# A change to a kernel

A Trainium2 kernel in Tile. Each change is traced through the code before it is run; then its result is given, and at the end why.

## The inputs

From the reference program:

~~~python
D_MODEL = 2048
BATCH = 1
SEQ = 256
DEPTH = 2
GRID_W = 64
N_MIXERS = 2
HEAD_DIM = 128
A_HEADS = 16
A_KV_HEADS = 4
ROPE_THETA = 10000.0
A_Q_BLOCK = 128
A_QKV_WIDTH = (A_HEADS + 2 * A_KV_HEADS) * HEAD_DIM
B_GROUPS = ((128, 1), (512, 4), (2048, 16))
B_HEADS_PER_GROUP = 8
B_Q_BLOCK = 64
B_WIDTH = len(B_GROUPS) * B_HEADS_PER_GROUP * HEAD_DIM
B_QKV_WIDTH = 3 * B_WIDTH
REL_BUCKETS = 32
REL_MAX_DISTANCE = 1024
D_FF = 5632
CONV_WIDTH = 3
EPS = 1e-6
NEG_INF = -1e30
N_A_LAYERS = (DEPTH + 1) // 2
N_B_LAYERS = DEPTH // 2
kernel_name = "hybrid_axial_gqa_dilated_convffn_encoder"
_drawn_inputs = setup_inputs
def setup_inputs(seed: int = 0) -> dict:
    key = jax.random.key(seed)
    ks = jax.random.split(key, 16)
    f32 = jnp.float32
    nrm = lambda k, shape, sc: jax.random.normal(k, shape, f32) * sc
    return {
        "x": jax.random.normal(ks[0], (BATCH, SEQ, D_MODEL), f32),
        "a_w_qkv": nrm(ks[1], (N_A_LAYERS, D_MODEL, A_QKV_WIDTH), D_MODEL ** -0.5),
        "a_w_o": nrm(ks[2], (N_A_LAYERS, A_HEADS * HEAD_DIM, D_MODEL), (A_HEADS * HEAD_DIM) ** -0.5),
        "a_q_gain": 1.0 + nrm(ks[3], (N_A_LAYERS, HEAD_DIM), 0.02),
        "a_k_gain": 1.0 + nrm(ks[4], (N_A_LAYERS, HEAD_DIM), 0.02),
        "b_w_qkv": nrm(ks[5], (N_B_LAYERS, D_MODEL, B_QKV_WIDTH), D_MODEL ** -0.5),
        "b_w_o": nrm(ks[6], (N_B_LAYERS, B_WIDTH, D_MODEL), B_WIDTH ** -0.5),
        "rel_bias": nrm(ks[7], (REL_BUCKETS, len(B_GROUPS) * B_HEADS_PER_GROUP), 0.5),
        "mix_norm": 1.0 + nrm(ks[8], (DEPTH, D_MODEL), 0.02),
        "ffn_norm": 1.0 + nrm(ks[9], (DEPTH, D_MODEL), 0.02),
        "w_up": nrm(ks[10], (DEPTH, D_MODEL, 2 * D_FF), D_MODEL ** -0.5),
        "conv_w": nrm(ks[11], (DEPTH, CONV_WIDTH, 2 * D_FF), CONV_WIDTH ** -0.5),
        "conv_b": nrm(ks[12], (DEPTH, 2 * D_FF), 0.01),
        "w_down": nrm(ks[13], (DEPTH, D_FF, D_MODEL), D_FF ** -0.5),
        "final_norm": 1.0 + nrm(ks[14], (D_MODEL,), 0.02),
    }
def setup_inputs(seed=0):
    import zlib
    import numpy as np
    out = dict(_drawn_inputs(seed))
    spreads = {}
    factors = {'a_q_gain': 8.0,
     'a_k_gain': 8.0,
     'mix_norm': 8.0,
     'conv_b': 5.507,
     'final_norm': 21.625,
     'ffn_norm': 4.929,
     'rel_bias': 3.565}
    for name, (base, spread) in spreads.items():
        noise = np.random.default_rng([zlib.crc32(name.encode()), seed]).standard_normal(out[name].shape)
        drawn = base * np.exp(spread * noise) if base else spread * noise
        out[name] = __import__('jax').numpy.asarray(drawn.astype(out[name].dtype))
    for name, factor in factors.items():
        out[name] = (out[name] * factor).astype(out[name].dtype)
    return out
~~~

## The kernel

This version passes the check below. Parts that the changes do not touch are left out, as marked.

~~~python
from contextlib import ExitStack
from functools import partial
import concourse.bass as bass
import concourse.tile as tile
from concourse import mybir
from concourse._compat import with_exitstack
F32 = mybir.dt.float32
F32R = mybir.dt.float32r
AF = mybir.ActivationFunctionType
ALU = mybir.AluOpType
AX = mybir.AxisListType
P = 128
D = 2048
NT = 256
NKT = D // P
EPS = 1e-6
NPAIR = 11
NROW = 32 * NPAIR
HALVES = ((0, 6), (6, 11))
SCALE = 128.0 ** -0.5
NRAW, NHL = 4, 4
AHEAD = 60
UP = 2, 4, 6, 8
MIX = (0, 1), (0, 2), (1, 1), (1, 2)
MIX_ORDER = (1, 0), (2, 0), (3, 0), (1, 1), (2, 1), (0, None), (3, 1)
EVEN = range(0, 16, 2)
UP_ORDER = (1, 0), (2, 0), (3, 0), (0, None), (1, 1), (2, 1), (3, 1)
NWARM = 11
QC = [(q, c) for q in range(4) for c in range(4)]
BY_POOL, BY_ACT, BY_DVE = QC[:7], QC[7:13], QC[13:]
@with_exitstack
def tile_encoder(ctx: ExitStack, tc: tile.TileContext, x, xT, w_a, w_ao, q_gain, k_gain, w_b, w_bo,
                 rel_bias, gains, w_up, conv, w_down, final_norm, rope, ident_c, onehot, out):
    nc = tc.nc
    PS = bass.MemoryType.PSUM
    cpool = ctx.enter_context(tc.tile_pool(name="cpool", bufs=1))
    hpool = ctx.enter_context(tc.tile_pool(name="hpool", bufs=1))
    spool = ctx.enter_context(tc.tile_pool(name="spool", bufs=1))
    small = ctx.enter_context(tc.tile_pool(name="small", bufs=2))
    accp = ctx.enter_context(tc.tile_pool(name="accp", bufs=4, space=PS))
    psp = ctx.enter_context(tc.tile_pool(name="psp", bufs=4, space=PS))
    dpool = ctx.enter_context(tc.tile_pool(name="dpool", bufs=1, space=bass.MemoryType.DRAM))
    ident = cpool.tile([P, P], F32, name="ident")
    gain = cpool.tile([P, 4, NKT], F32, name="gain")
    nhalf = cpool.tile([P, 8], F32, name="nhalf")
    act0 = cpool.tile([P, 8], F32, name="act0")
    nc.gpsimd.memset(nhalf, -0.5)
    nc.scalar.dma_start(gain, gains)
    nc.scalar.activation(act0, nhalf, AF.Copy)
    nc.gpsimd.dma_start(ident, ident_c)
    h = hpool.tile([P, 2, D], F32, name="h")
    small.tile([P, 8], F32, name="space", bufs=1)
    uid = [0]
    def nm(s):
        uid[0] += 1
        return f"{s}_{uid[0]}"
    def ps_tile():
        return psp.tile([P, 512], F32, tag="ps", name=nm("ps"))
    turn = [0]
    def copy(o, i):
        turn[0] ^= 1
        if turn[0]:
            nc.scalar.activation(o, i, AF.Copy)
        else:
            nc.vector.tensor_copy(o, i)
    pending, spare, beside = [], [], []
    def start(gen):
        if next(gen, StopIteration) is not StopIteration:
            pending.append(gen)
    def step(mid=False):
        if mid:
            beside[:] = [g for g in beside if next(g, StopIteration) is not StopIteration]
            return
        while pending:
            if next(pending[0], StopIteration) is not StopIteration:
                return
            pending.pop(0)
        if spare and next(spare[0], StopIteration) is StopIteration:
            spare.pop(0)
    def drain(keep=0):
        while len(pending) > keep or beside:
            step(True)
            if len(pending) > keep:
                step()
    extra, count = [None], [0]
    def raw_tile():
        count[0] += 1
        if extra[0] and count[0] % 3 == 0:
            pool, tags = extra[0]
            tags.append(tags.pop(0))
            return pool.tile([P, 2, 512], F32, tag=tags[0], name=nm("raw"), bufs=2 if len(tags) == 1 else 1)
        return spool.tile([P, 2, 512], F32, tag="raw", name=nm("raw"), bufs=NRAW)
    newest, evac = [None], [None]
    def of_m(x, m):
        return x[m] if isinstance(x, tuple) else x[:, m * P:(m + 1) * P]
    def feed(accs, lhs, kg, wap, first, last, by_m=False, pieces=1, mid=None, begun=()):
        raws, w = [], 2048 // pieces
        for i in range(max(pieces, 2)):
            if pieces < 4 or i % 2 == 0:
                raws.append(raw_tile())
            w = min(w, 1024)
            r = raws[-1].rearrange("p a c -> p (a c)")
            k = i % 2 if pieces == 4 else 0
            nc.sync.dma_start(r[:, k * w:(k + 1) * w], wap[:, i * w:(i + 1) * w])
            if mid is not None:
                mid(i)
        def mms(order):
            for m, kt in order:
                (wh, wl), j = hls[kt // 2], kt % 2
                xh, xl = lhs[4 * kg + kt][:2]
                st, sp = first and kt == 0 and m not in begun, last and kt == 3
                xh, xl = of_m(xh, m), of_m(xl, m)
                nc.tensor.matmul(accs[m], xh, wh[:, j, :], start=st, stop=False)
                nc.tensor.matmul(accs[m], xh, wl[:, j, :], start=False, stop=False)
                nc.tensor.matmul(accs[m], xl, wh[:, j, :], start=False, stop=sp)
        hls = []
        for s in range(2):
            wh = spool.tile([P, 2, 512], F32R, tag="wh", name=nm("wh"), bufs=NHL)
            wl = spool.tile([P, 2, 512], F32R, tag="wl", name=nm("wl"), bufs=NHL)
            r = raws[s]
            with tc.high_priority(offset=AHEAD):
                for i in range(max(pieces // 2, 1)):
                    c = slice(i, i + 1) if pieces == 4 else slice(0, 2)
                    nc.scalar.activation(wh[:, c], r[:, c], AF.Copy)
                    newest[0] = nc.vector.tensor_tensor(wl[:, c], r[:, c], wh[:, c].bitcast(F32), ALU.subtract)
            hls.append((wh, wl))
            if not by_m:
                for kt in (2 * s, 2 * s + 1):
                    mms([(m, kt) for m in range(2)])
                    step(kt % 2 == 0)
        if by_m:
            mms([(m, kt) for m in range(2) for kt in range(4)])
    def new_acc():
        return [accp.tile([P, 512], F32, tag="acc", name=nm("acc")) for _ in range(2)]
    def project(w, n, lhs, kgs, by_m=False):
        accs = new_acc()
        for i, kg in enumerate(kgs):
            end = i == len(kgs) - 1
            feed(accs, lhs, kg, w[n, kg], i == 0, end, by_m and end)
        return accs
    def fast_unit(acc, pick, wap0, wap1, begun, end, spot):
        def load(wap, i):
            r = raw_tile()
            nc.sync.dma_start(r.rearrange("p a c -> p (a c)"), wap[:, i * 1024:(i + 1) * 1024])
            return r
# ... lines 146 to 148 left out
        for i, (q, r) in enumerate(((1, b11), (2, b21), (3, b22), (5, t1), (7, b12), (6, t2), (4, t4))):
            wh = spool.tile([P, 2, 512], F32R, tag="wh", name=nm("wh"), bufs=NHL)
            wl = spool.tile([P, 2, 512], F32R, tag="wl", name=nm("wl"), bufs=NHL)
# ... lines 152 to 157 left out
            for j in range(2):
                st = q not in begun and j == 0
                sp = q in end and j == 1
                a, b = (x[j] if isinstance(x, tuple) else x[:, j] for x in (xh, xl))
                nc.tensor.matmul(acc[q], a, wh[:, j], start=st, stop=False)
                nc.tensor.matmul(acc[q], a, wl[:, j], start=False, stop=False)
                nc.tensor.matmul(acc[q], b, wh[:, j], start=False, stop=sp)
            begun.add(q)
            if spot is not None:
                step(i % 2 == 0)
    def fold(acc, n0, n1, one, two):
        def hs(m, n):
            return h[:, m, n * 512:(n + 1) * 512]
# ... lines 171 to 185 left out
    def pair(wd, ns, lhs, order, spot, folds, post, hurry=0, ready=None):
        (a2, a4), (a3, a8) = new_acc(), new_acc()
        acc, begun = {2: a2, 3: a3, 4: a4, 8: a8}, set()
        sides = [a2, a4], [a3, a8]
        fasts = [kg for kg, side in order if side is None]
        added = []
        def finish(side):
            add_residual(sides[side], ns[side])
            added.append(side)
        def closing():
            yield from fold(acc, *ns, *folds())
            for side in range(2 if post else 0):
                yield
                while side not in added:
                    yield
                post(ns[side])
        for i, (kg, side) in enumerate(order):
            while ready is not None and kg not in ready:
                step()
            if side is None:
                if kg == fasts[0]:
                    while beside:
                        step(True)
                    while ready is not None and "u" not in ready:
                        step()
                    acc.update({q: ps_tile() for q in (1, 5, 6, 7)})
                later = {s for _, s in order[i + 1:]}
                end = [q for q, s in ((1, None), (5, None), (6, None), (7, None), (2, 0), (4, 0), (3, 1))
                       if not later & {None, s}]
                fast_unit(acc, lhs[-1 - kg], wd[ns[0], kg], wd[ns[1], kg], begun, end, spot)
                if kg == fasts[-1]:
                    beside.append(closing())
                    if 0 not in later:
                        finish(0)
                continue
            mine = ((2, 4), (3, 8))[side]
            end = not any(s in (side, None) for _, s in order[i + 1:])
            feed(sides[side], lhs, kg, wd[ns[side], kg], not begun.issuperset(mine), end,
                 begun=[m for m in range(2) if mine[m] in begun])
            begun.update(mine)
            for _ in range(hurry):
                if pending:
                    step()
            if end:
                finish(side)
    def project_last(w, n, lhs, kgs, first_done, last_done):
# ... lines 232 to 235 left out
        for kg in kgs[-2:]:
            hls = []
            for i in range(2):
                raw = raw_tile()
                wh, wl = (spool.tile([P, 2, 512], F32R, tag=t, name=nm(t), bufs=NHL) for t in ("wh", "wl"))
# ... lines 241 to 246 left out
        def mms(o, m, cols, kg, hls, first, last):
            for kt in range(4):
                (wh, wl), j = hls[kt // 2], kt % 2
                xh, xl = lhs[4 * kg + kt][:2]
                xh, xl = of_m(xh, m), of_m(xl, m)
                nc.tensor.matmul(o, xh, wh[:, j, cols], start=first and kt == 0, stop=False)
                nc.tensor.matmul(o, xh, wl[:, j, cols], start=False, stop=False)
                nc.tensor.matmul(o, xl, wh[:, j, cols], start=False, stop=last and kt == 3)
# ... lines 255 to 282 left out
    def split_in_order(hi, lo, src):
        tc.keep_in_program_order(nc.scalar.activation(hi, src, AF.Copy))
        tc.keep_in_program_order(nc.vector.tensor_tensor(lo, src, hi.bitcast(F32), ALU.subtract))
    def split(hi, lo, src):
        if lo is None:
            copy(hi, src)
            return
        nc.scalar.activation(hi, src, AF.Copy)
        nc.vector.tensor_tensor(lo, src, hi.bitcast(F32), ALU.subtract)
    def split_scaled(hi, lo, src, sc):
        nc.scalar.activation(hi, src, AF.Copy, scale=sc)
        if lo is None:
            return
        nc.vector.scalar_tensor_tensor(lo, src, sc, hi.bitcast(F32), ALU.mult, ALU.subtract)
    def mm3(o, lhsT, rhs, ls, rs, start, stop):
        (lh, ll), (rh, rl) = lhsT, rhs
        if ll is None:
            nc.tensor.matmul(o, lh[ls], rh[rs], start=start, stop=stop)
            return
        nc.tensor.matmul(o, lh[ls], rh[rs], start=start, stop=False)
        nc.tensor.matmul(o, lh[ls], rl[rs], start=False, stop=False)
        nc.tensor.matmul(o, ll[ls], rh[rs], start=False, stop=stop)
    def pair_tile(pool, shape, tag, bufs=1, whole=False):
        if whole:
            return pool.tile(shape, F32, tag=tag + "h", name=nm(tag), bufs=bufs), None
        return tuple(pool.tile(shape, F32R, tag=tag + c, name=nm(tag + c), bufs=bufs) for c in "hl")
    def new_hT(kt):
        t = hpool.tile([P, 2 * NT], F32R, tag=f"x{kt}", name=nm("xh"))
        return t[:, :NT], t[:, NT:], t
    def pair_slot(kt, shape, dt=F32, name="pr"):
        return hpool.tile(shape, dt, tag=f"a{kt // 2}", name=nm(name))
    def new_slots(kts):
        slots = {}
        for kt in kts[::2]:
            t = slots["t", kt] = pair_slot(kt, [P, 4, NT], F32R, "a")
            for j in range(2):
                slots[kt + j] = t[:, 2 * j], t[:, 2 * j + 1]
        return slots
    def sumsq_cols(ss, n, junk):
        for m in range(2):
            nc.scalar.activation(junk(), h[:, m, n * 512:(n + 1) * 512], AF.Square,
                                 accum_out=ss[:, m, n:n + 1])
    def quad_tile(pool, tag, bufs=1):
        return pool.tile([P, 4, 8, 32], F32, tag=tag, name=nm("quad"), bufs=bufs)
    def wide_tile(pool, tag, bufs=1):
        return pool.tile([P, 8, P], F32, tag=tag, name=nm("wide"), bufs=bufs)
    def quad_T(quad, at, src):
        nc.vector.transpose(quad[:, :, at, :], src.rearrange("p (x c t) -> p c x t", c=4, t=32))
    def quad_move(o, quad, qcs=QC):
        for q, c in qcs:
            nc.gpsimd.tensor_copy(o[32 * c:32 * c + 32, :, 32 * q:32 * q + 32],
                                  quad[32 * q:32 * q + 32, c])
    def block_T(o, s, b, g):
        rows, cols = slice(32 * g, 32 * g + 32), slice(32 * b, 32 * b + 32)
        nc.vector.transpose(o[cols].rearrange("p a (m t) -> p a m t", m=2)[:, :, :, rows],
                            s[rows].rearrange("p m (a c) -> p a m c", c=P)[:, :, :, cols])
    next_space = [None]
    def quad_place(o, quad, which, pool):
        for i in which:
            q, c = QC[i]
            dst, src = o[32 * c:32 * c + 32, :, 32 * q:32 * q + 32], quad[32 * q:32 * q + 32, c]
            if i in pool:
                nc.gpsimd.tensor_copy(dst, src)
            else:
                nc.scalar.activation(dst, src, AF.Copy)
    def late_transpose(hT, n, g, pool, tag, new_quad):
        def put(kt, src):
            hT[kt] = new_hT(kt)
            split_scaled(*hT[kt][:2], src, gain[:, g, kt:kt + 1])
# ... lines 352 to 384 left out
    def rsqrt_mean(dst, ss, n, eps=EPS):
        w = ss.shape[-1]
        ms = small.tile([P, w], F32, tag="ms", name=nm("ms"))
        nc.vector.tensor_scalar(ms, ss, 1.0 / n, eps, op0=ALU.mult, op1=ALU.add)
        nc.gpsimd.tensor_tensor(dst, ms, nhalf[:, :w], ALU.pow)
    warm = spool.tile([P, 2, 512], F32R, tag="wl", name="warm", bufs=NHL)
    nc.vector.memset(warm[:, 0, :].bitcast(F32), 0.0)
    wps = ps_tile()
    for _ in range(NWARM):
        nc.tensor.matmul(wps, warm[:, 0, :P], warm[:, 0, :], start=True, stop=True)
    def finish_rstd(ss):
        tot = small.tile([P, 2], F32, tag="tot", name=nm("tot"))
        nc.vector.tensor_reduce(tot, ss, axis=AX.X, op=ALU.add)
        rstd = small.tile([P, 2], F32, tag="rstd", name=nm("rstd"))
        rsqrt_mean(rstd, tot, D)
        return rstd
    def add_residual(accs, n):
        for m in range(2):
            hs = h[:, m, n * 512:(n + 1) * 512]
            nc.vector.tensor_tensor(hs, accs[m], hs, ALU.add)
    def new_ss():
        return small.tile([P, 2, 4], F32, tag="ss", name=nm("ss"))
    def junk_of(pool):
        return lambda: pool.tile([P, 512], F32, tag="junk", name=nm("junk"))
    def load_taps(l):
        cr = spool.tile([P, 3, P], F32, tag="cr", name=nm("cr"), bufs=1)
        cw = spool.tile([P, NROW], F32, tag="cw", name=nm("cw"), bufs=1)
# ... lines 412 to 414 left out
        def turn():
            yield
            t = ps_tile()
            for a in range(3):
                w = min(P, NROW - a * P)
                nc.tensor.transpose(t[:, a * P:a * P + w], cr[:w, a, :], ident[:w, :w])
            nc.vector.tensor_copy(cw, t[:, :NROW])
        return cw, turn()
    def evac_scaled(pool, accs, rstd, bufs=2):
        o = pool.tile([P, 2, 512], F32, tag="stg", name=nm("stg"), bufs=bufs)
        for m in range(2):
            evac[0] = nc.scalar.activation(o[:, m, :], accs[m], AF.Copy, scale=rstd[:, m:m + 1])
        return o
    def sums_begun(lhs, kg, r, st, wait=0):
        for _ in range(wait):
# ... lines 430 to 443 left out
    def sums_made(lhs, kg, at, st, picks):
        own = [pair_slot(at + 2 * i, [P, 4, 2, P], F32R, "s") for i in range(2)]
        split_in_order(*own, st.rearrange("p i (j t) -> p i j t", j=2))
        pick = {q: tuple(tuple(lhs[4 * kg + b + j][i][:, m * P:(m + 1) * P] for j in range(2)) for i in range(2))
                for q, b, m in ((1, 0, 0), (2, 2, 0), (4, 2, 1))}
        for q, i in ((5, 0), (6, 1), (7, 2), (3, 3)):
            pick[q] = own[0][:, i], own[1][:, i]
        picks[kg] = pick
    def sums(lhs, kg, at, r, st, picks):
        yield from sums_begun(lhs, kg, r, st)
        sums_made(lhs, kg, at, st, picks)
    def up_pair(w, ns, lhs, order, picks, junk, fold_tile, first_done):
        (a2, a4), (a3, a8) = new_acc(), new_acc()
        acc, begun = {2: a2, 3: a3, 4: a4, 8: a8}, set()
        sides = (a2, a4), (a3, a8)
        tt = nc.vector.tensor_tensor
        for i, (kg, side) in enumerate(order):
            later = {s for _, s in order[i + 1:]}
            if side is None:
                acc.update({q: ps_tile() for q in (1, 5, 6, 7)})
                end = [q for q, s in ((1, None), (5, None), (6, None), (7, None), (2, 0), (4, 0), (3, 1))
                       if not later & {None, s}]
                fast_unit(acc, picks[kg], w[ns[0], kg], w[ns[1], kg], begun, end, None)
            else:
                mine = ((2, 4), (3, 8))[side]
                feed(sides[side], lhs, kg, w[ns[side], kg], not begun.issuperset(mine),
                     not later & {side, None}, begun=[m for m in range(2) if mine[m] in begun])
                begun.update(mine)
            if 0 in begun or not begun >= {1, 2} or later & {0, None}:
                continue
            begun.add(0)
            a, t = junk(), fold_tile()
            v, w_ = t[:, 0], t[:, 1]
# ... lines 477 to 488 left out
    def ffn(l, hT, ss_in, cw, g_next, last, side=None):
        with tc.tile_pool(name=nm("fpool"), bufs=1) as fp:
            junk = junk_of(fp)
            next_space[0] = fp, ("quad", 2), ("cv", 1)
            quad_tile(fp, "quad", 2)
            wide_tile(fp, "cv")
            fp.tile([P, 6, 2, P], F32R, tag="sx", name=nm("sx"), bufs=2)
            drain(1)
            step()
            rstd = finish_rstd(ss_in)
            part = small.tile([P, 2], F32, tag="part", name=nm("part"), bufs=1)
            hTn, ss = {}, new_ss()
            fins = []
            def fin(c0, c1):
                return fins[c0 // 512][:, c0 % 512:(c1 - 1) % 512 + 1]
            def load_fin():
                for n in range(4):
                    fins.append(hpool.tile([P, 512], F32, tag=f"x{n}", name=nm("fin")))
                    nc.gpsimd.dma_start(fins[n], final_norm[n * 512:(n + 1) * 512].partition_broadcast(P))
            def tap(n, j, i):
                k = 16 * n + 4 * (0, 2, 1, 3)[i] + j
                return cw[:, k:k + 1]
            def u_tile(i):
                return fp.tile([P, 4 * 2 * 129], F32, tag=f"u{i}", name=nm("u"))
            us = []
            def spot(i):
                return u_tile(i)[:, :1024].rearrange("p (a c) -> p a c", a=2)
            def folds():
                return [fp.tile([P, 2, 512], F32, tag=t, name=nm("fold")) for t in ("stg", "st")]
            def st_tile():
                return fp.tile([P, 2, 512], F32, tag="st", name=nm("fold"))
            def new_us():
                us[:] = [u_tile(i).rearrange("p (j m t) -> p j m t", j=4, m=2) for i in range(3)]
                for u in us:
                    nc.gpsimd.memset(u[:, :, 0, P:], 0.0)
            def halves(v):
                return v.rearrange("p (m t) -> p m t", m=2)
            def conv(blk):
                n, u, c = blk
                for j in range(4):
                    tc.keep_in_program_order(nc.scalar.activation(
                        halves(c[:, j]), u[:, j, :, :P], AF.Identity, bias=tap(n, j, 3), scale=tap(n, j, 1)))
                    if j == 1:
                        yield
                flat = u.rearrange("p j m t -> p j (m t)")
                for j in range(4):
                    cj = halves(c[:, j])
                    for i, o in ((0, 0), (2, 1)):
                        nc.vector.scalar_tensor_tensor(cj, halves(flat[:, j, o:o + NT])[:, ::-1], tap(n, j, i), cj,
                                                       ALU.mult, ALU.add)
                    if j == 1:
                        yield
            def turned(s, u, at_once=False):
                quad = quad_tile(fp, "quad", 2)
                for m in range(2):
                    quad_T(quad, slice(m, 8, 2), s[:, m])
                def move(i, put):
                    q, c = QC[i]
                    put(u[32 * c:32 * c + 32, :, :, 32 * q:32 * q + 32],
                        quad[32 * q:32 * q + 32, c].rearrange("p (j m) t -> p j m t", m=2))
                for i in range(0, 16, 2):
                    move(i, nc.gpsimd.tensor_copy)
                if not at_once:
                    yield
                for i in range(1, 16, 2):
                    move(i, partial(nc.scalar.activation, func=AF.Copy))
            def gate_gen(accs, blk, value):
                s = evac_scaled(fp, accs, rstd, 1)
                yield
                yield from turned(s, blk[1])
                if value is not None:
                    for _ in range(1 if blk[0] not in UP else 4 if value[5] // 4 - 1 in fast else 3):
                        yield
                    with tc.issue_after(evac[0].ins):
                        nc.scalar.activation(value[3], value[3], AF.Silu)
                    yield from product(value)
            def product(value):
                n, u, cv, cg, _, _ = value
                yield from conv((n, u, cv))
                nc.vector.tensor_tensor(cv, cg, cv, ALU.mult)
            def value_gen(accs, blk, gate, last):
                s = evac_scaled(fp, accs, rstd, 1)
                yield
                if gate[0] + 1 in (p for _, p in HALVES):
                    yield from turned(s, blk[1], True)
                    yield
                    yield from conv(gate)
                    nc.scalar.activation(gate[2], gate[2], AF.Silu)
                    yield
                    yield from act_split(last)
                    return
                yield from turned(s, blk[1])
                wait = 5 if last is None or gate[0] + 1 in UP else 4 if gate[0] in UP else 2
                if gate[0] + 1 in UP and last is not None and last[5] // 4 in fast:
                    for _ in range(wait):
                        yield
                    wait = 1
                if last is not None:
                    for _ in act_split(last):
                        yield
                        wait -= 1
                    wait -= 1
                for _ in range(max(wait, 1)):
                    yield
                yield from conv(gate)
            def act_split(value):
                slots, k0 = value[4:]
                cv = value[2]
                if k0 // 4 in fast:
                    slots[-1 - k0 // 4], *parts = combined(cv, k0)
                    if hf == 1:
                        plain_too(k0, 20 + 2 * fast.index(k0 // 4), *parts)
                    ready.add(k0 // 4)
                    yield
                    return
                slots.update(new_slots(range(k0, k0 + 4)))
                for j in range(4):
                    hi, lo = slots[k0 + j]
                    tc.keep_in_program_order(nc.scalar.activation(hi, cv[:, j, :], AF.Copy))
                    nc.vector.tensor_tensor(lo, cv[:, j, :], hi.bitcast(F32), ALU.subtract)
                    if j == 1:
                        yield
                ready.add(k0 // 4)
            def combined(cv, k0):
                v = cv.rearrange("p (b j) (m t) -> p b j m t", b=2, m=2)
                st = fp.tile([P, 4, 2, P], F32, tag="quad", name=nm("st"), bufs=2)
                a11, a21, a12, a22 = v[:, 0, :, 0], v[:, 0, :, 1], v[:, 1, :, 0], v[:, 1, :, 1]
# ... lines 616 to 618 left out
                sx = fp.tile([P, 6, 2, P], F32R, tag="sx", name=nm("sx"), bufs=2)
# ... lines 620 to 627 left out
            def plain_too(k0, spot, v, sx):
                c = pair_slot(spot, [P, 2, 2, P], F32R, "c")
                split_in_order(c[:, 0], c[:, 1], v[:, 0, :, 1])
                for kt in range(4):
                    b, j = divmod(kt, 2)
                    one = (sx[:, 4, j], sx[:, 5, j]) if b else (c[:, 0, j], c[:, 1, j])
                    slots[k0 + kt] = (sx[:, b, j], one[0]), (sx[:, 2 + b, j], one[1])
            def flush(value):
                yield
                yield from product(value)
                ready.add("u")
                yield
                yield
                yield from act_split(value)
            def next_u():
                us.append(us.pop(0))
                return us[0]
# ... lines 645 to 647 left out
            for hf, (p0, p1) in enumerate(HALVES):
# ... lines 649 to 653 left out
                for p in range(p0, p1):
                    k0 = 4 * (p - p0)
                    cg = fp.tile([P, 4, NT], F32, tag="cg", name=nm("cg"))
                    cv = fp.tile([P, 4, NT], F32, tag="cv", name=nm("cv"))
                    gate, value = (p, next_u(), cg), (NPAIR + p, next_u(), cv, cg, slots, k0)
                    def gate_done(accs, gate=gate, last_value=last_value):
                        gen = gate_gen(accs, gate, last_value)
                        if gate[0] in UP:
                            next(gen)
                            beside.append(gen)
                        else:
                            start(gen)
                    first = partial(sums, hT, 0, 16, cg, cv, picks)
                    if p == p0 and hf == 1:
                        sums_made(hT, 0, 16, early[1], picks)
                    if p == 0:
                        va = project2(w_up[l], 0, NPAIR, hT, kgs, 1, gate_done, None, (), [first])
                    elif p in UP:
                        va = up_pair(w_up[l], (p, NPAIR + p), hT, UP_ORDER, picks, junk, st_tile, gate_done)
                    else:
                        gate_done(project(w_up[l], p, hT, kgs))
                        va = project(w_up[l], NPAIR + p, hT, kgs)
                    extra[0] = fp, ["raw2"]
                    start(value_gen(va, value, gate, last_value))
                    last_value = value
                    if p == 1 and side is not None:
                        spare.append(side())
                start(flush(last_value))
                def post(n):
                    if hf == 1 and last:
                        for m in range(2):
                            hs = h[:, m, n * 512:(n + 1) * 512]
                            nc.scalar.activation(junk(), hs, AF.Square, accum_out=ss[:, m, n:n + 1])
                            nc.gpsimd.tensor_tensor(hs, hs, fin(n * 512, (n + 1) * 512), ALU.mult)
                        if n == 2:
                            nc.vector.tensor_reduce(part, ss[:, :, :3], axis=AX.X, op=ALU.add)
                            nc.vector.tensor_scalar(part, part, 1.0 / D, EPS, op0=ALU.mult, op1=ALU.add)
                    elif hf == 1:
                        sumsq_cols(ss, n, junk)
                        start(late_transpose(hTn, n, g_next, fp, "cg", lambda: quad_tile(fp, "quad", 2)))
                def done(accs, n):
                    add_residual(accs, n)
                    post(n)
                def square_into(hs, sc):
                    nc.vector.scalar_tensor_tensor(junk()[:, :hs.shape[-1]], hs, 1.0, hs, ALU.mult, ALU.mult,
                                                   accum_out=sc)
                def root(sc, base):
                    ms = small.tile([P, 1], F32, tag="ms", name=nm("ms"))
                    nc.vector.tensor_scalar(ms, sc, 1.0 / D, base, op0=ALU.mult, op1=ALU.add)
                    r = small.tile([P, 1], F32, tag="rstd", name=nm("rstd"))
                    nc.gpsimd.tensor_tensor(r, ms, nhalf[:, :1], ALU.pow)
                    return r
                outv = out.rearrange("(p m) c -> m p c", m=2)
                def put(m, c0, c1, how, r):
                    hs = h[:, m, c0:c1]
                    if how == "fin":
                        nc.vector.scalar_tensor_tensor(hs, hs, r, fin(c0, c1), ALU.mult, ALU.mult)
                    elif how == "act":
                        nc.scalar.activation(hs, hs, AF.Copy, scale=r)
                    else:
                        nc.vector.tensor_scalar(hs, hs, r, None, op0=ALU.mult)
                def send(m, c0, c1, eng):
                    eng.dma_start(outv[m, :, c0:c1], h[:, m, c0:c1])
                def first_out(acc):
                    hs = h[:, 0, 1536:]
                    nc.vector.tensor_tensor(hs, acc, hs, ALU.add)
                    square_into(hs, ss[:, 0, 3:4])
                    r = root(ss[:, 0, 3:4], part[:, 0:1])
                    put(0, 1536, 2048, "fin", r)
                    put(0, 0, 1024, "act", r)
                    put(0, 1024, 1536, "act", r)
                    send(0, 0, 1024, nc.sync)
                    send(0, 1024, 2048, nc.sync)
                def last_out(acc, parts):
                    hs = h[:, 1, 1536:]
                    nc.vector.tensor_tensor(hs, acc, hs, ALU.add)
                    s2 = small.tile([P, 2], F32, tag="s2", name=nm("s2"), bufs=1)
# ... lines 731 to 733 left out
                    base = small.tile([P, 1], F32, tag="base", name=nm("base"), bufs=1)
                    nc.vector.tensor_scalar(base, s2[:, 0:1], 1.0 / D, part[:, 1:2], op0=ALU.mult, op1=ALU.add)
                    nc.gpsimd.tensor_tensor(ha, ha, fin(1536, 1536 + NT), ALU.mult)
                    nc.vector.tensor_tensor(hb, parts[1], hb, ALU.add)
                    square_into(hb, s2[:, 1:2])
# ... lines 739 to 746 left out
                    send(1, 1536, 2048, nc.sync)
                np_ = p1 - p0
                wd = w_down[l][:, p0:p1]
                if last and hf == 1:
                    load_fin()
                rest = [kg for kg in range(np_) if kg not in fast]
                both = {kg: [(kg, 0), (kg, 1)] for kg in rest}
                f0, f1 = ([(kg, None)] for kg in fast)
                if hf == 0:
                    for ns in (0, 1), (2, 3):
                        if ns[0] == 2:
                            early = [fp.tile([P, 4, NT], F32, tag=t, name=nm(t)) for t in ("cg", "cv")]
# ... lines 759 to 776 left out
                if last:
                    while beside:
                        step(True)
                    project_last(wd, 3, slots, list(range(np_)), first_out, last_out)
                else:
                    done(project(wd, 3, slots, list(range(np_))), 3)
            assert not spare
            extra[0] = None
        return hTn, ss
    def out_proj(w, slots, kgs, late, g_next, junk, pool, tag, new_quad, cuts=(), units=None):
        hTn, ss = {}, new_ss()
        def post(n):
            sumsq_cols(ss, n, junk)
            start(late_transpose(hTn, n, g_next, pool, tag, new_quad))
        def done(accs, n):
            add_residual(accs, n)
            post(n)
# ... lines 794 to 809 left out
    def recombined(kg, slots, own, tmp):
# ... lines 811 to 829 left out
        slots[-1 - kg] = pick
    def evac_split(pool, accs, rstd, whole=None):
        hi, lo = pair_tile(pool, [P, 2, 512], "v") if whole is None else (whole, None)
        for m in range(2):
            split_scaled(hi[:, m, :], lo if lo is None else lo[:, m, :], accs[m], rstd[:, m:m + 1])
        return hi, lo
# ... lines 836 to 848 left out
    def heads_T_dve(o, s, pool, tag):
        hi, lo = o
        t = hi if lo is None else pool.tile([P, 4, NT], F32, tag=tag, name=nm("tT"))
        for b in range(4):
            if b:
                yield
            for g in range(4):
                block_T(t, s, b, g)
        if lo is not None:
            split(hi, lo, t)
    def mixer_a():
        with tc.tile_pool(name="apool", bufs=1) as ap:
# ... lines 861 to 863 left out
            rp = ap.tile([P, 2, 2, P], F32, tag="pTh", name="rp", bufs=4)
            gbs = ap.tile([P, 4, P], F32, tag="pTl", name="gbs", bufs=4)
            tabs = {}
            rstd = []
            def tables():
                nc.sync.dma_start(rp, rope)
                for i, (nme, g) in enumerate((("k", k_gain), ("q", q_gain))):
                    gb = gbs[:, i, :]
                    nc.sync.dma_start(gb, g.partition_broadcast(P))
                    ct = ap.tile([P, 2, P], F32, name="ct_" + nme)
                    st = ap.tile([P, 2, P], F32, name="st_" + nme)
# ... lines 875 to 882 left out
            def load_xT(n):
                xt = ap.tile([P, 4, NT], F32, tag=("qTh", "qTl", "vh", "vl")[n], name=nm("xt"))
                def load(j0, j1):
                    nc.sync.dma_start(xt[:, j0:j1, :], xT[:, 4 * n + j0:4 * n + j1, :])
                def prep(j):
                    kt = 4 * n + j
                    hT[kt] = new_hT(kt)
                    split_scaled(*hT[kt][:2], xt[:, j, :], gain[:, 0, kt:kt + 1])
# ... lines 891 to 896 left out
                def mid(i):
                    if i < 3:
                        load(i + 1, i + 2)
                    prep(i)
                return mid
            def load_x(n):
                nc.sync.dma_start(h[:, :, n * 512:(n + 1) * 512],
                                  x[:, n * 512:(n + 1) * 512].rearrange("(p m) c -> p m c", m=2))
                sumsq_cols(ss_in, n, junk)
# ... lines 906 to 919 left out
            def qk_post(accs, which, keep, scale=1.0, spread=False):
                s = evac_scaled(ap, accs, rstd[0], 1)
                ct, st = tabs[which]
                ssq = small.tile([P, 8], F32, tag="ssq", name=nm("ssq"))
                r = small.tile([P, 8], F32, tag="rqk", name=nm("rqk"), bufs=3)
                ro = ap.tile([P, 2, 512], F32, tag="ro", name=nm("ro"))
                t2 = ap.tile([P, 2, 512], F32, tag="t2", name=nm("t2"))
# ... lines 927 to 952 left out
            def k_gen(accs):
                keep = []
                yield from qk_post(accs, "k", keep)
                ro, rk = keep
                yield
                for m in range(2):
                    kv = ro[:, m, :].rearrange("p (a c) -> p a c", a=4)
                    nc.vector.tensor_tensor(kv, kv, rk[:, 4 * m:4 * m + 4, None].to_broadcast([P, 4, P]),
                                            ALU.mult)
                yield
                yield from heads_T_dve(kT, ro, ap, "t2")
# ... lines 964 to 967 left out
            def attend(g, accs):
                keep = []
                yield from qk_post(accs, "q", keep, SCALE, g > 0)
                ro, rq = keep
                rqv = rq.rearrange("p (m a) -> p m a", m=2)
                qT = pair_tile(ap, [P, 4, NT], "qT")
                yield
                beside.append(weigh(g, ro, rq, rqv, qT))
            def weigh(g, ro, rq, rqv, qT):
# ... lines 977 to 979 left out
                for i in range(4):
# ... lines 981 to 985 left out
                    mx = small.tile([P, 2], F32, tag="mx", name=nm("mx"), bufs=3)
# ... lines 987 to 992 left out
                    l = small.tile([P, 2], F32, tag="l", name=nm("l"), bufs=3)
# ... lines 994 to 1023 left out
            def new_pT():
                return pair_tile(ap, [P, 4, P], "pT", 4)
            def turn_pair(i, prs):
                quad = pair_slot(16 + i, [P, 4, 8, 32], name="quad")
                for j in range(2):
                    yield
                    quad_T(quad, slice(4 * j, 4 * j + 4), prs[j].rearrange("p m c -> p (m c)"))
                return quad
            def by_transfer(g, i, prs):
                quad = yield from turn_pair(i, prs)
                there = dpool.tile([P, 4, 256], F32, tag="there", name=nm("there"), bufs=3)
# ... lines 1035 to 1046 left out
                def pTs():
                    for j in range(2):
                        pT = new_pT()
                        split_in_order(*(t.rearrange("p x (q t) -> p q x t", q=4) for t in pT),
                                       o[:, :, 4 * j:4 * j + 4, :])
                        yield pT
                yield from times_v(g, i, pTs())
            def by_copies(g, i, prs):
                quad = yield from turn_pair(i, prs)
                o = pair_slot(20 + i, [P, 8, P], name="wide")
                quad_move(o, quad)
                for _ in range(3):
                    yield
                def pTs():
                    for j in range(2):
                        pT = new_pT()
                        split_in_order(*pT, o[:, 4 * j:4 * j + 4])
                        yield pT
                yield from times_v(g, i, pTs())
            def by_identity(g, i, prs):
                def pTs():
                    for j in range(2):
                        t = ps_tile().rearrange("p (x c) -> p x c", c=P)
                        for m in range(2):
                            for kt in range(2):
                                nc.tensor.transpose(t[:, 2 * m + kt, :], prs[j][:, m, kt * P:(kt + 1) * P], ident)
                        pT = new_pT()
                        split(*pT, t)
                        yield pT
# ... lines 1076 to 1082 left out
    scr = dpool.tile([24, 1024], F32, name="scr")
    def bias_lines():
        oc, oh, ln = (pair_slot(kt, [P, 1024], dt, t) for kt, t, dt in ((22, "oc", F32), (20, "oh", F32R), (14, "ln", F32)))
        nc.gpsimd.dma_start(oc, onehot)
        rb = small.tile([P, 24], F32, name="rb", bufs=1)
# ... lines 1088 to 1091 left out
        rh, rl = (small.tile([P, 24], F32R, name=t, bufs=1) for t in ("rh", "rl"))
# ... lines 1093 to 1103 left out
    def mixer_b(hT, ss_in):
        with tc.tile_pool(name="bpool", bufs=1) as bp:
# ... lines 1106 to 1112 left out
            btg = bp.tile([P, 2, 4, P], F32, tag="btg", name="btg")
            def lines(first, start, n=4):
                return bass.AP(tensor=scr.tensor, offset=scr.offset + first * 1024 + start - (P - 1),
                               ap=[[1, P], [1024, n], [1, P]])
            def biases(hf, g):
                if g == 0:
                    bt0 = [bp.tile([P, 2, 2, NT], F32, tag=f"e{n}", name=nm("bt0")) for n in range(2)]
# ... lines 1120 to 1131 left out
            def tmp():
                return bp.tile([P, 4, NT], F32, tag="pT", name=nm("tmp"), bufs=2)
            def fold_tile():
                return bp.tile([P, 2, 512], F32, tag="vh", name=nm("fold"))
            cw, turn = load_taps(1)
            allp = slice(None)
            for hf in range(2):
                nmx = small.tile([P, 3, 8], F32, tag="nmx", name=nm("nmx"))
                lsum = small.tile([P, 3, 8], F32, tag="lsum", name=nm("lsum"))
                nmv = nmx.rearrange("p g (m a) -> p g m a", m=2)
                probs = []
                e = small.tile([P, 3, 8], F32, tag="e", name=nm("e"))
                def heads(o, s):
                    hi, lo = o
                    t = hi if lo is None else bp.tile([P, 4, NT], F32, tag="vl", name=nm("tT"))
# ... lines 1147 to 1158 left out
                def k_gen(accs, kT):
                    ks = evac_scaled(bp, accs, rstd)
                    yield
                    yield from heads(kT, ks)
                def s_gen(g, accs, kT, bts, nmx=nmx, lsum=lsum, nmv=nmv, probs=probs, e=e):
# ... lines 1164 to 1169 left out
                    W = NT if g == 0 else P
                    for i in range(4):
# ... lines 1172 to 1177 left out
                        lg = bp.tile([P, 2, NT], F32, tag="lg", name=nm("lg"), bufs=2)
# ... lines 1179 to 1199 left out
                    mn = small.tile([P, 8], F32, tag="mn", name=nm("mn"))
# ... lines 1201 to 1210 left out
                def value_stage(hf=hf, probs=probs, e=e, vs=vs):
# ... lines 1212 to 1226 left out
                    def place(quad, n):
                        o = wide_tile(bp, ("kTh", "kTl", "qTh", "qTl")[n])
                        if hf == 1 and n > 1:
                            quad_place(o, quad, range(16), EVEN)
                        else:
                            quad_move(o, quad)
                        if n < 2:
                            for i in range(2):
                                turned[0, 2 * n + i] = o[:, 4 * i:4 * i + 4].rearrange("p x c -> p (x c)")
                        else:
                            for i in range(4):
                                turned[n - 1, i] = o[:, 2 * i:2 * i + 2].rearrange("p x c -> p (x c)")
                    def new_quad():
                        return quad_tile(bp, "stg", 2)
                    def round_head(i):
                        both = bp.tile([P, 2, 2 * NT], F32R, tag="pT", name=nm("pT"), bufs=2)
                        pTs[i] = hi, lo = both[:, 0], both[:, 1]
                        src = turned.pop((0, i))
                        tc.keep_in_program_order(nc.scalar.activation(hi, src, AF.Copy))
                        nc.vector.tensor_tensor(lo, src, hi.bitcast(F32), ALU.subtract)
# ... lines 1247 to 1298 left out
                        def k_done(accs, g=g, kTs=kTs):
                            kTs.append(pair_tile(bp, [P, 4, NT], "kT", 1, g > 0))
                            gen = k_gen(accs, kTs[0])
                            next(gen)
                            beside.append(gen)
# ... lines 1304 to 1316 left out
                v12 = [bp.tile([P, 2, 512], F32, tag=f"e{n}", name=nm("v12")) for n in range(2)]
# ... lines 1318 to 1322 left out
            def own(kg):
                return pair_tile(bp, [P, 4, NT], "qT" if kg else "kT")
            def spot(i):
                t = ("vh", 1) if i == 0 else ("pT", 2)
                return bp.tile([P, 2, 512], F32, tag=t[0], name=nm("sum"), bufs=t[1])
            def folds():
                return [bp.tile([P, 2, 512], F32, tag=t, name=nm("fold")) for t in ("btg", "vh")]
# ... lines 1330 to 1335 left out
def _bucket(rel):
    import numpy as np
    nb, exact = 16, 8
    n = np.abs(rel)
    nf = np.maximum(n, 1).astype(np.float32)
    big = exact + (np.log(nf / np.float32(exact)) / np.float32(np.log(1024 / exact))
                   * np.float32(nb - exact)).astype(np.int32)
    big = np.minimum(big, nb - 1)
    return np.where(rel > 0, nb, 0) + np.where(n < exact, n, big)
# ... lines 1345 to 1364 left out
    return rope, np.eye(P, dtype=np.float32), oh
def _pack(w):
    k, n = w.shape
    return w.reshape(k // 512, 4, P, n // 512, 512).transpose(3, 0, 2, 1, 4).reshape(n // 512, k // 512, P, 2048)
def kernel(**inputs):
# ... lines 1370 to 1377 left out
    conv = np.concatenate([a["conv_w"], a["conv_b"][:, None, :]], axis=1)
    conv = conv[:, [0, 2, 1, 3]].reshape(2, 4, 2 * NPAIR, 512).transpose(0, 2, 1, 3).reshape(2, 2 * NPAIR, 1, 2048)
# ... lines 1380 to 1400 left out
    for name, v in ins:
        v = np.ascontiguousarray(v)
        arrays[f"in_{name}_dram"] = v
        args.append(nc.dram_tensor(f"in_{name}_dram", v.shape, mybir.dt.from_np(v.dtype), kind="ExternalInput").ap())
    args.append(nc.dram_tensor("out_0_dram", (NT, D), F32, kind="ExternalOutput").ap())
# ... lines 1406 to 1410 left out
~~~

## The check

Each version is built for the chip and then run in the instruction-level simulator with its race detector on. The run must end, and the outputs must be finite and agree with the reference within bounds. A version can fail by a data race, a semaphore race, a deadlock, NaN or inf, wrong values, a read of memory that it has not written, or a refusal by the build. The simulator fills memory that was never written with NaN and refuses most reads of bytes that still belong to an earlier tile. Tile gives a tile its slot at its first write; tiles of one tag take their slots in the order in which the code first writes them, while other ready work may be reordered; a deadlock over slots is found when the kernel is built.

## Change 1, to the kernel above

~~~diff
--- before.py
+++ after.py
@@ -538,6 +538,29 @@
                                                        ALU.mult, ALU.add)
                     if j == 1:
                         yield
+            def flat_of(u):
+                return u.rearrange("p j m t -> p j (m t)")
+            def conv_begun(blk):
+                n, u, c = blk
+                t = fp.tile([P, 4, NT], F32, tag="raw2", name=nm("side"))
+                flat = flat_of(u)
+                for j in range(4):
+                    tc.keep_in_program_order(nc.scalar.activation(
+                        halves(c[:, j]), u[:, j, :, :P], AF.Identity, bias=tap(n, j, 3), scale=tap(n, j, 1)))
+                    nc.gpsimd.tensor_scalar(halves(t[:, j]), halves(flat[:, j, :NT])[:, ::-1], tap(n, j, 0), None,
+                                            op0=ALU.mult)
+                    if j == 1:
+                        yield
+                nc.gpsimd.dma_start(c.rearrange("p j t -> p (j t)"), t.rearrange("p j t -> p (j t)"),
+                                    accum_op=ALU.add)
+                yield
+                for j in range(4):
+                    nc.gpsimd.tensor_scalar(u[:, j], u[:, j], tap(n, j, 2), None, op0=ALU.mult)
+            def conv_ended(blk):
+                n, u, c = blk
+                side = flat_of(u)[:, :, 1:NT + 1].rearrange("p j (m t) -> p j m t", m=2)[:, :, ::-1]
+                cv = c.rearrange("p j (m t) -> p j m t", m=2)
+                nc.vector.tensor_tensor(cv, cv, side, ALU.add)
             def turned(s, u, at_once=False):
                 quad = quad_tile(fp, "quad", 2)
                 for m in range(2):
@@ -561,12 +584,18 @@
                         yield
                     with tc.issue_after(evac[0].ins):
                         nc.scalar.activation(value[3], value[3], AF.Silu)
-                    yield from product(value)
-            def product(value):
+                    yield from product(value, True)
+                if blk[0] + 1 not in (p for _, p in HALVES):
+                    yield from conv_begun(blk)
+            def product(value, begun=False):
                 n, u, cv, cg, _, _ = value
-                yield from conv((n, u, cv))
+                if begun:
+                    conv_ended((n, u, cv))
+                else:
+                    yield from conv((n, u, cv))
                 nc.vector.tensor_tensor(cv, cg, cv, ALU.mult)
             def value_gen(accs, blk, gate, last):
+                blk = blk[:3]
                 s = evac_scaled(fp, accs, rstd, 1)
                 yield
                 if gate[0] + 1 in (p for _, p in HALVES):
@@ -590,7 +619,8 @@
                     wait -= 1
                 for _ in range(max(wait, 1)):
                     yield
-                yield from conv(gate)
+                conv_ended(gate)
+                yield from conv_begun(blk)
             def act_split(value):
                 slots, k0 = value[4:]
                 cv = value[2]
@@ -673,7 +703,7 @@
                     else:
                         gate_done(project(w_up[l], p, hT, kgs))
                         va = project(w_up[l], NPAIR + p, hT, kgs)
-                    extra[0] = fp, ["raw2"]
+                    extra[0] = None if p + 1 < p1 else (fp, ["raw2"])
                     start(value_gen(va, value, gate, last_value))
                     last_value = value
                     if p == 1 and side is not None:
~~~

### Trace

1. The diff, hunk by hunk.
 - Hunk 1 adds `flat_of`, `conv_begun` and `conv_ended`. `conv_begun` takes a side tile `t` of [P, 4, 256] F32 under tag "raw2" in `fp`. It writes `c` by ScalarE, writes `t` by GpSimd, adds `t` into `c` by an accumulating DMA on the Pool queue, then scales `u[:, j]` in place on GpSimd. `conv_ended` adds a shifted view of `u` into `c` on VectorE.
 - Hunk 2 makes `gate_gen` call `product(value, True)` and then `conv_begun(blk)`, except for the last pair of a half. `product` gains `begun`, and `value_gen` cuts `blk` to three items.
 - Hunk 3 replaces `conv(gate)` at the tail of `value_gen` by `conv_ended(gate)` and `conv_begun(blk)`.
 - Hunk 4 gives `extra[0]` the tag "raw2" only after the last pair of a half, and None otherwise.

2. Arithmetic of the split. A `u` tile holds 4*2*129 = 1032 elements, seen as j=4, m=2, t=129, so each j has a flat row of 258.
 - Columns 0..127 are m=0, 128 is the zero column, 129..256 are m=1, and 257 is m=1, t=128.
 - Old tap 0 reads flat 0..255 with halves reversed. The new `flat[:, j, :NT]` is the same span with the same reversal, into `t`.
 - Old tap 2 reads flat 1..256 reversed. `conv_ended` reads `[:, :, 1:NT + 1]`, which is 1..256, reversed over m.
 - The scale by `tap(n, j, 2)` is applied beforehand, and the zero column stays zero. The values agree with the old sum.

3. Does the in-place scale destroy data that tap 0 or the centre tap still needs? All four centre activations and all four `t` products are written before the scaling loop. They read `u` and the scale writes `u`, so Tile records a write-after-read dependency and a semaphore covers it. The DMA reads `t` and `c`, not `u`. This closes on the code order.

4. Which elements does the scaling loop read? The line is `nc.gpsimd.tensor_scalar(u[:, j], u[:, j], tap(n, j, 2), None, op0=ALU.mult)`. For j=0 the operand is [P, 2, 129], flat 0..257; for j=1 it is 258..515; for j=3 it is 774..1031. Each trip therefore includes column 257 of its row, that is, m=1, t=128.

5. Who writes that column first?
 - `new_us` does `nc.gpsimd.memset(u[:, :, 0, P:], 0.0)`, which is m=0 only: column 128.
 - `turned` writes `u[32 * c:32 * c + 32, :, :, 32 * q:32 * q + 32]` with q in 0..3, so t runs 0..31, 32..63, 64..95, 96..127. For q=3 the last t is 127, never 128.
 - The old `conv` reads `u[:, j, :, :P]`, flat 0..255 and flat 1..256. None of them reaches 257, so the passing version never needed that column.
 - `spot(i)` makes separate tiles under the same tags, covering only elements 0..1023; a write through it belongs to another tile and does not initialise the `us` tiles.
 - `conv_begun` itself writes column 257 only with the result of reading it.
 - Lines 649 to 653 are left out; no printed line writes the column.

6. First trip: p=0. The gate block is (0, u, cg) and 0+1 = 1 is not in {6, 11}, so `gate_gen` runs `conv_begun` after `turned`. After the DMA is issued and one yield, j=0 reads columns 0..257 of `u`. Column 257 is either never written, hence NaN, or bytes of an older tile in that space. For the middle pair p=3 the tiles are the same three handles; once its first scale has run, the column has been written. The last pairs, p=5 and p=10, skip `conv_begun`. The fault thus sits at the first scale of each `u` tile and does not depend on the schedule.

7. Could the NaN merely pass harmlessly? The product lands back in column 257, and `conv_ended` reads 1..256, so the output would not depend on it. The read itself is still of unwritten bytes, which the check lists as a failure.

8. Is the accumulating DMA ordered? It is issued from GpSimd, which the Trainium skill gives as the only path for accumulation during DMA. The skill also warns that nothing holds the destination between the DMA's read and its write. Here `c` has its earlier writer on ScalarE and its next user on VectorE, both in Tile's dependency tracking; `c` is whole and contiguous, and each element is named once. No unordered access shows.

9. Are blocks begun before they are ended in program order? `conv_begun` has two yields, after j=1 and after the DMA. Old `conv` also had two. In `value_gen` the old `conv(gate)` is replaced by an immediate `conv_ended` and `conv_begun`, keeping two; in `gate_gen` the old `product` had two, now taken by `conv_begun`. The p=0 gate gains two but enters `pending` ahead of its value through `start`, as 0 is not in `UP`. For the UP gates p=2, 4 and 8 in `beside`, the scaling ends where the old product ended, and the value's `act_split(last)` already had to follow that product. The code placed in those intervals keeps the needed order as far as the printed lines show.

10. Slots of `cg` and `cv`, one each. `gate_gen` finishes the product of p-1, which reads the old `cg`, before `conv_begun` first writes the new one. `value_gen` runs `act_split(last)`, which reads the old `cv`, before `conv_begun(blk)` writes the new one. The final value of a half goes through `flush` with `begun` False and was returned before `conv_begun`, so it still receives the full `conv`.

11. Tag "raw2". `raw_tile` asks for bufs=2 with [P, 2, 512], 4096 bytes a partition; `t` asks for the pool's default of 1 with [P, 4, 256], also 4096 bytes. How the builder takes two counts for one tag is not shown, so nothing rests on it. The bytes do not grow beyond the two slots of before.

12. Weighing. The surest fault is the read of `u[:, j, 1, 128]` at the first scale of each `u` tile: certain on every schedule and met within the first pair. The mixed slot count is only a doubt. The forecast is a failure by a read of unwritten memory, with NaN on the way as the nearest alternative label.

Verdict before the run: it reads memory that it has not written, or goes out of bounds (chance of passing: 7 in 100).

### Result

The version was refused by the build.

~~~text
AssertionError: In a pool, same tags must have the same bufs, align_bytes and offset, but bufs 2 != 1 or align_bytes 32 != 32 or offset None != None for raw2
  line 790, in ffn: pair(wd, ns, slots, both[0] + both[3] + [(4, 0)] + f0 + [(4, 1), (5, 0)] + f1 + [(5, 1)], spot, folds,
  line 223, in pair: feed(sides[side], lhs, kg, wd[ns[side], kg], not begun.issuperset(mine), end,
  line 100, in feed: raws.append(raw_tile())
  line 91, in raw_tile: return pool.tile([P, 2, 512], F32, tag=tags[0], name=nm("raw"), bufs=2 if len(tags) == 1 else 1)
~~~

## Trying a fix

Step 11 left open what two counts for one tag do: the build refuses them. `t` in `conv_begun` takes "raw2" with the default of 1, `raw_tile` asks for 2. The side tile must ask for 2. Steps 4 to 6's read of unwritten column 257 is mended too.

~~~diff
--- before.py
+++ after.py
@@ -543,5 +543,5 @@
             def conv_begun(blk):
                 n, u, c = blk
-                t = fp.tile([P, 4, NT], F32, tag="raw2", name=nm("side"))
+                t = fp.tile([P, 4, NT], F32, tag="raw2", name=nm("side"), bufs=2)
                 flat = flat_of(u)
                 for j in range(4):
@@ -556,5 +556,6 @@
                 yield
                 for j in range(4):
-                    nc.gpsimd.tensor_scalar(u[:, j], u[:, j], tap(n, j, 2), None, op0=ALU.mult)
+                    side = flat[:, j, 1:NT + 1]
+                    nc.gpsimd.tensor_scalar(side, side, tap(n, j, 2), None, op0=ALU.mult)
             def conv_ended(blk):
                 n, u, c = blk
~~~

Both users of "raw2" now ask for two slots of 4096 bytes, the total of the passing kernel. The scale covers columns 1 to 256, exactly what `conv_ended` reads, all written by `turned` or the memset. The main risk is a hidden fault: `first` lends `cg` and `cv` of the first pair to `sums` as scratch, and both are now written earlier than before. Whether `sums` ends first rests on left-out lines of `project2`. Chance of passing: 56 in 100.

The patched version passed the check.

The run confirms that two equal counts on "raw2" satisfy the build, and that the risk named for `cg` and `cv`, which leaned on left-out lines of `project2`, gave no failure. The patched version was not run on a chip. No run tested the equal counts with the old scale, so no run shows that the narrower scale is needed. The patch cures the fault and keeps the whole change; the side tile still shares two slots with raw tiles. A tag of its own would avoid that but, with "raw2" kept at two slots, take more bytes.

## Why change 1 failed

The rule comes from the message: in one pool, every tile of a tag must be asked for with the same `bufs`, `align_bytes` and `offset`; here only `bufs` differed. A request that names no count takes the pool's own, here from `tc.tile_pool(name=nm("fpool"), bufs=1)`. Before the change the printed lines asked for "raw2" only through `raw_tile`, whose one-tag list always gave the same count, so no second request could disagree.

On a chip. The build refuses this version, so no program exists and nothing reaches a chip.

The trace in hindsight. Step 11 stood on the fault. It set `bufs=2` beside "the pool's default of 1" and then wrote "How the builder takes two counts for one tag is not shown, so nothing rests on it". A tag's tiles share one set of slots, so two counts leave the size of the set undefined, and both numbers were already on the page. The same step's space total presupposes that the builder accepts both.

Step 12 then called the mixed slot count "only a doubt" and ranked the column read above it as "certain on every schedule and met within the first pair", although a build refusal precedes every simulated instruction.

The read in steps 4 to 6 does follow from the printed lines, with lines 649 to 653 left out, but no run reached it: the first was refused by the build, and the patched version no longer has it, because it scales `flat[:, j, 1:NT + 1]`, columns 1 to 256.

To carry over. When a change asks for a tile under a tag that already exists in the pool, list every request for that tag with its explicit or default `bufs`, and with its `align_bytes` and `offset`, and check that they are equal. Rank a mismatch ahead of any fault that needs the program to run.
